# A change to a kernel

A Trainium2 kernel in Tile for eight cores. Each change is traced through the code before it is run; then its result is given, and at the end why.

## The inputs

From the reference program:

~~~python
D_MODEL = 1024
BATCH = 1
SEQ = 256
DEPTH = 2
GRID_W = 64
CTX_LEN = 256
N_HEADS = D_MODEL // 128
HEAD_DIM = 64
V_DIM = 2 * HEAD_DIM
QK_WIDTH = N_HEADS * 2 * HEAD_DIM
V_WIDTH = N_HEADS * V_DIM
F_GROUPS = 4
F_WIDTH = D_MODEL // 2
F_GROUP_DIM = F_WIDTH // F_GROUPS
IN_WIDTH = 2 * QK_WIDTH + V_WIDTH + F_WIDTH
Q_BLOCK = 128
ROPE_THETA = 10000.0
ROPE_AXIS_DIM = HEAD_DIM // 2
ROPE_HALF = ROPE_AXIS_DIM // 2
ATTN_SCALE = HEAD_DIM ** -0.5
N_EXPERTS = 16
N_GROUPS = 4
EXPERTS_PER_GROUP = N_EXPERTS // N_GROUPS
TOP_K = 2
D_EXPERT = D_MODEL // 2
EPS = 1e-6
kernel_name = "hybrid_diffattn_fourier_groupmoe_dit"
_drawn_inputs = setup_float32
def setup_float32(seed: int = 0) -> dict:
    key = jax.random.key(0)
    ks = jax.random.split(key, 24)
    f32 = jnp.float32
    L, D = DEPTH, D_MODEL
    nrm = lambda k, shape, s: jax.random.normal(k, shape, f32) * s
    return {
        "x": nrm(ks[0], (BATCH, SEQ, D), 1.0),
        "c": nrm(ks[1], (BATCH, D), 1.0),
        "ctx": nrm(ks[2], (BATCH, CTX_LEN, D), 1.0),
        "c_ctx": nrm(ks[3], (D,), 1.0),
        "w_ada": nrm(ks[4], (L, D, 6 * D), 0.5 * D ** -0.5),
        "b_ada": nrm(ks[5], (L, 6 * D), 0.02),
        "g_norm1": 1.0 + nrm(ks[6], (L, D), 0.02),
        "w_in": nrm(ks[7], (L, D, IN_WIDTH), D ** -0.5),
        "lam_qk": nrm(ks[8], (L, 4, HEAD_DIM), 0.1),
        "g_subln": 1.0 + nrm(ks[9], (L, V_DIM), 0.02),
        "w_attn_out": nrm(ks[10], (L, V_WIDTH, D), V_WIDTH ** -0.5),
        "w_four_out": nrm(ks[11], (L, F_WIDTH, D), F_WIDTH ** -0.5),
        "w_gate": nrm(ks[12], (L, D, 2 * D), D ** -0.5),
        "b_gate": nrm(ks[13], (L, 2 * D), 0.02),
        "w_out": nrm(ks[14], (L, D, D), D ** -0.5),
        "g_norm2": 1.0 + nrm(ks[15], (L, D), 0.02),
        "w_router": nrm(ks[16], (D, N_EXPERTS), D ** -0.5),
        "b_router": nrm(ks[17], (N_EXPERTS,), 0.01),
        "w_e_gate": nrm(ks[18], (L, N_EXPERTS, D, D_EXPERT), D ** -0.5),
        "w_e_up": nrm(ks[19], (L, N_EXPERTS, D, D_EXPERT), D ** -0.5),
        "w_e_down": nrm(ks[20], (L, N_EXPERTS, D_EXPERT, D), D_EXPERT ** -0.5),
        "g_final": 1.0 + nrm(ks[21], (D,), 0.02),
    }
def setup_float32(seed=0):
    import zlib
    import numpy as np
    out = dict(_drawn_inputs(seed))
    spreads = {}
    factors = {'g_norm1': 4.028, 'lam_qk': 3.019, 'g_subln': 3.098, 'b_gate': 4.179, 'g_final': 2.75}
    for name, (base, spread) in spreads.items():
        noise = np.random.default_rng([zlib.crc32(name.encode()), seed]).standard_normal(out[name].shape)
        drawn = base * np.exp(spread * noise) if base else spread * noise
        out[name] = __import__('jax').numpy.asarray(drawn.astype(out[name].dtype))
    for name, factor in factors.items():
        out[name] = (out[name] * factor).astype(out[name].dtype)
    return out
def setup_inputs():
    return {k: jnp.asarray(v).astype(jnp.bfloat16) for k, v in setup_float32(0).items()}
~~~

## The kernel

This version passes the check below. Parts that the changes do not touch are left out, as marked.

~~~python
import math
import numpy as np
import concourse.bass as bass
import concourse.tile as tile
from concourse import mybir
bf = mybir.dt.bfloat16
f32 = mybir.dt.float32
hp = mybir.dt.float16
ALU = mybir.AluOpType
ACT = mybir.ActivationFunctionType
AX = mybir.AxisListType
G = [list(range(8))]
R8 = ("core_a", "core_b", "hbm")
EPS = 1e-6
CAPS = (128, 80)
def input_shard_spec():
    return {
        "c": (None, R8),
        "x": (None, None, R8),
        "ctx": (None, None, R8),
        "g_norm1": (None, R8),
        "g_norm2": (None, R8),
# ... lines 23 to 33 left out
def host_tables():
# ... lines 35 to 37 left out
    C = np.zeros((128, 256), np.float32)
    S = np.zeros((128, 256), np.float32)
# ... lines 40 to 44 left out
        S[p] = np.sin(ang[:, ax, i]) * (-1.0 if half == 0 else 1.0)
# ... lines 46 to 49 left out
    CF, SF = np.cos(th) / math.sqrt(128), np.sin(th) / math.sqrt(128)
# ... lines 51 to 54 left out
    CL, SL = (np.cos(ph) / 16).astype(np.float32), (-np.sin(ph) / 16).astype(np.float32)
    L = np.stack([CL.reshape(2, 128, 256), SL.reshape(2, 128, 256)], 0).transpose(2, 1, 0, 3)
# ... lines 57 to 68 left out
def kernel(tc, ins, outs):
    nc = tc.nc
    import ml_dtypes
    C, S, perm, dft, L, tri, tie, iot, iotcol = host_tables()
# ... lines 73 to 83 left out
    with (
        tc.tile_pool(name="w", bufs=1) as W,
        tc.tile_pool(name="act", bufs=1) as A,
        tc.tile_pool(name="tmp", bufs=2) as T,
        tc.psum_pool(name="ps", bufs=1) as PS,
    ):
        def mm(shape, dt=f32):
            return PS.tile(shape, dt, name="mm", tag="mm", bufs=6)
        def tp(shape, dt=hp):
            return PS.tile(shape, dt, name="tp", tag="tp", bufs=2)
        def big(shape, nm, dt=hp):
            return A.tile(shape, dt, name=nm, tag="big", bufs=2)
        def t1(shape, nm, dt=hp):
            return T.tile(shape, dt, name=nm, tag="t1", bufs=4)
        def t2(shape, nm, dt=f32):
            return T.tile(shape, dt, name=nm, tag="t2", bufs=3)
        V, SC, GP, PE = nc.vector, nc.scalar, nc.gpsimd, nc.tensor
        cT = A.tile([128, 2], bf, name="cT")
        nc.sync.dma_start(out=cT[:, 0:1], in_=ins["c_ctx"].rearrange("(p o) -> p o", o=1))
        nc.sync.dma_start(out=cT[:, 1:2], in_=ins["c"].rearrange("o p -> p o"))
        xs = A.tile([128, 4, 128], bf, name="xs")
        ident = A.tile([128, 128], bf, name="ident")
        gn1 = A.tile([128, 2], bf, name="gn1")
        nc.scalar.dma_start(out=xs[:, 0:2, :], in_=ins["ctx"][0].rearrange("(t p) d -> p t d", p=128))
        nc.scalar.dma_start(out=xs[:, 2:4, :], in_=ins["x"][0].rearrange("(t p) d -> p t d", p=128))
        wada = [W.tile([128, 6144], bf, name="wada0", tag="wada")]
# ... lines 110 to 112 left out
        win = [W.tile([128, 8, 512], bf, name="win0", tag="win")]
        wgt = [W.tile([128, 8, 256], bf, name="wgt0", tag="wgt")]
        wao = [W.tile([128, 8, 128], bf, name=f"wao{l}") for l in range(2)]
        w4 = [W.tile([128, 8, 128], bf, name=f"w4{l}") for l in range(2)]
        wo = [W.tile([128, 8, 128], bf, name=f"wo{l}") for l in range(2)]
        weg = [W.tile([128, 2, 8, 512], bf, name=f"weg{l}", tag="weg", bufs=1) for l in range(1)]
        weu = [W.tile([128, 2, 8, 512], bf, name=f"weu{l}", tag="weu", bufs=1) for l in range(1)]
        wed = [W.tile([128, 2, 4, 1024], bf, name=f"wed{l}", tag="wed", bufs=1) for l in range(1)]
        def load_in(l, D, part=("qk", "vf")):
            src = ins["w_in"][l].rearrange("(k p) n -> p k n", p=128)
            if "qk" in part:
                for j in (1, 0):
                    D(win[l][:, :, j * 128:(j + 1) * 128], src[:, :, bass.ds(pid * 128 + j * 1024, 128)])
            if "vf" in part:
                D(win[l][:, :, 384:512], src[:, :, bass.ds((pid // 2) * 128 + 3072, 128)])
                D(win[l][:, :, 256:384], src[:, :, bass.ds(pid * 128 + 2048, 128)])
        def load_gate(l, D):
            src = ins["w_gate"][l].rearrange("(k p) n -> p k n", p=128)
            D(wgt[l][:, :, 0:128], src[:, :, own])
            D(wgt[l][:, :, 128:256], src[:, :, bass.ds(pid * 128 + 1024, 128)])
        def load_rest(l, D):
            D(wao[l][:], ins["w_attn_out"][l].rearrange("(k p) n -> p k n", p=128))
            s4 = ins["w_four_out"][l].rearrange("(k p) n -> p k n", p=64)
            D(w4[l][0:64], s4)
            D(w4[l][64:128], s4)
            D(wo[l][:], ins["w_out"][l].rearrange("(k p) n -> p k n", p=128))
        def load_down(l, D, e, n):
            c = slice(n * 512, (n + 1) * 512)
            D(wed[l][:, e, :, c], ins["w_e_down"][l, e].rearrange("(k p) n -> p k n", p=128)[:, :, c])
        def load_gate_up(l, D, e):
            D(weg[l][:, e], ins["w_e_gate"][l, e].rearrange("(k p) n -> p k n", p=128))
        def load_up(l, D, e):
            load_gate_up(l, D, e)
            D(weu[l][:, e], ins["w_e_up"][l, e].rearrange("(k p) n -> p k n", p=128))
        def load_down(l, D, e):
            D(wed[l][:, e], ins["w_e_down"][l, e].rearrange("(k p) n -> p k n", p=128))
        def hold(dma, trig):
            tc.add_manual_dep(dma.ins, trig.ins.name, mybir.DependencyInfo(mybir.DependencyClass.Sync, mybir.DependencyReason.DATA), reason="yields to what comes first")
            return dma
        probes = A.tile([1, 16], hp, name="probes")
        probed = []
        def arrived(ap):
            i = len(probed)
            probed.append(nc.sync.dma_start(out=probes[0:1, i:i + 1], in_=ap))
            trig = probed[-1]
            def load(out, src):
                d = nc.sync.dma_start(out=out, in_=src)
                tc.add_manual_dep(d.ins, trig.ins.name, mybir.DependencyInfo(mybir.DependencyClass.NoSync, mybir.DependencyReason.DATA), reason="queued behind")
            return load
        def behind(op, name):
            tc.add_manual_dep(op.ins, name, mybir.DependencyInfo(mybir.DependencyClass.NoSync, mybir.DependencyReason.DATA), reason="queued behind")
        def held(trig):
            return lambda out, src: hold(nc.sync.dma_start(out=out, in_=src), trig)
        k16 = A.tile([128, 128 + 1024 + 128 + 1152], hp, name="k16")
        k32 = A.tile([128, 512 + 16 + 9], f32, name="k32")
# ... lines 168 to 172 left out
        def weights1b(D):
            wgt.append(W.tile([128, 8, 256], bf, name="wgt1", tag="wgt"))
            load_gate(1, D)
            load_rest(1, D)
            weg.append(W.tile([128, 2, 8, 512], bf, name="weg1", tag="weg", bufs=1))
            weu.append(W.tile([128, 2, 8, 512], bf, name="weu1", tag="weu", bufs=1))
            wed.append(W.tile([128, 2, 4, 1024], bf, name="wed1", tag="wed", bufs=1))
            load_up(1, D, 0)
            load_down(1, D, 0)
        def small(name, shape, src, dt=bf):
            t = A.tile(shape, dt, name=name)
            nc.gpsimd.dma_start(out=t[:], in_=src)
            return t
        bgt = A.tile([128, 2, 2], bf, name="bgt")
        bada = A.tile([128, 2, 6], bf, name="bada")
# ... lines 188 to 198 left out
        wrf = A.tile([128, 16], f32, name="wrf")
        brf = A.tile([128, 16], f32, name="brf")
        nlam = A.tile([128, 2], f32, name="nlam")
        gs = A.tile([128, 2], f32, name="gs")
        bgh = A.tile([128, 2, 2], f32, name="bgh")
        g32 = A.tile([128, 1], f32, name="g32")
        def small_math(trig):
# ... lines 206 to 210 left out
            ls = A.tile([128, 4], f32, name="ls")
# ... lines 212 to 219 left out
        onesh = A.tile([128, 128], hp, name="onesh")
        V.memset(onesh[:], 1.0)
        vpid = nc.vector.partition_id()
        onesf = A.tile([128, 1], f32, name="onesf")
        V.memset(onesf[:], 1.0)
        identh = A.tile([128, 128], hp, name="identh")
        V.tensor_copy(identh[:], ident[:])
        mhalf = A.tile([128, 4], f32, name="mhalf")
        V.memset(mhalf[:], -0.5)
        shrz = A.tile([128, 8, 128], hp, name="shrz")
        GP.memset(shrz[:], 0.0)
        indz = A.tile([128, 2, 128], hp, name="indz")
        GP.memset(indz[:], 0.0)
        th = T.tile([128, 2], f32, name="th")
        SC.activation(th[:], cT[:], ACT.Tanh, scale=0.5)
        V.tensor_scalar(th[:], th[:], 0.5, 0.5, ALU.mult, ALU.add)
        sT = A.tile([128, 2], bf, name="sT")
        V.tensor_tensor(sT[:], th[:], cT[:], ALU.mult)
        def allgather(out_ap, in_ap, pattern, kind="repeat"):
            with tc.collective(replica_groups=G, shared_outs=[out_ap], sems=1) as cc:
                (recv,) = cc.sems
                inc = cc.remote_dma_broadcast_einops(out_ap, in_ap, remote_sem=recv, **{kind: pattern})
                sent = list(nc.all_instructions())[-1]
                cc.wait_inc(recv, inc, acquire=[out_ap])
            return sent
        def ada_send(l, chunks, tag):
            n = len(chunks)
            psr = mm([128, n * 16])
            for i, j in enumerate(chunks):
                for s in range(8):
                    c0 = i * 16 + s * 2
                    PE.matmul(psr[:, c0:c0 + 2], lhsT=wada[l][:, j * 1024 + s * 128:j * 1024 + (s + 1) * 128], rhs=sT[:], start=True, stop=True)
            snd = A.tile([128, 8, n, 2], f32, name="snd" + tag)
            done = V.tensor_copy(snd[:].rearrange("p s j t -> p j s t"), psr[:].rearrange("p (j s t) -> p j s t", j=n, s=8))
            if tag == "0":
                load_in(0, held(done), ("qk",))
            rcv = A.tile([128, 8, n * 2], f32, name="rcv" + tag)
            allgather(rcv[:], snd[:].rearrange("p s j t -> p s (j t)"), "R p S f -> S p R f", kind="rearrange")
            return l, chunks, tag, rcv
        def ada_recv(l, chunks, tag, rcv, after=None):
            n = len(chunks)
            m = A.tile([128, n, 2], f32, name="mada" + tag)
            red = V.tensor_reduce(m[:].rearrange("p j t -> p (j t)"), rcv[:].rearrange("p r f -> p f r"), AX.X, ALU.add)
            if after is not None:
                hold(red, after)
            V.tensor_tensor(m[:], m[:], bada[:, l, chunks[0]:chunks[0] + n].unsqueeze(2).broadcast_to([128, n, 2]), ALU.add)
            return {j: m[:, i] for i, j in enumerate(chunks)}
        def scale_of(sc, g, nm):
            a = A.tile([128, 2], f32, name=nm)
            V.tensor_scalar(a[:], sc, 1.0, g, ALU.add, ALU.mult)
            return a
        wvu = [A.tile([128, 8, 256], hp, name=f"wvu{l}", tag="wvu", bufs=1) for l in range(1)]
        def fold_turn(l, name):
            if l:
                wvu.append(A.tile([128, 8, 256], hp, name="wvu1", tag="wvu", bufs=1))
            SC.copy(wvu[l][:, :, 0:128], win[l][:, :, 256:384])
            wts = []
            for k in range(0, 8, 4):
                pt = tp([128, 4, 128], bf)
                for i in range(4):
                    t = PE.transpose(pt[:, i], win[l][:, k + i, 384:512], ident[:])
                    if name is not None:
                        behind(t, name)
                wt = t1([128, 4, 128], "wt", bf)
                SC.copy(wt[:], pt[:])
                wts.append(wt)
            return wts
        def fold_dft(l, wts, name):
            for k, wt in zip((0, 4), wts):
                pu = mm([128, 4, 128])
                for i in range(4):
                    d = PE.matmul(pu[:, i], lhsT=wt[:, i], rhs=dftc[:], start=True, stop=True)
                    if name is not None:
                        behind(d, name)
                V.tensor_copy(wvu[l][:, k:k + 4, 128:256], pu[:])
        xT = A.tile([128, 512], f32, name="xT")
        pt = tp([128, 512], bf)
        for t in range(4):
            PE.transpose(pt[:, t * 128:(t + 1) * 128], xs[:, t], ident[:])
        V.tensor_copy(xT[:], pt[:])
        def sumsq(xT_ap, n, dst):
            sq = t2([128, n], "sq")
            SC.activation(sq[:], xT_ap, ACT.Square)
            for t in range(n // 128):
                PE.matmul(dst(t), lhsT=sq[:, t * 128:(t + 1) * 128], rhs=onesf[:], start=True, stop=True)
        def rstd_of(ss, nt, nm, after=None):
            rc = A.tile([128, nt], f32, name="rc" + nm)
            V.tensor_scalar(rc[:], ss, 1.0 / 1024, EPS, ALU.mult, ALU.add)
            done = GP.tensor_tensor(rc[:], rc[:], mhalf[:, 0:nt], ALU.pow)
            if after is not None:
                behind(done, after.name)
            return rc
        def rstd_send(xT_ap, n, nm):
            nt = n // 128
            p1 = mm([128, nt])
            sumsq(xT_ap, n, lambda t: p1[:, t:t + 1])
            s1 = A.tile([128, nt], f32, name="s1" + nm, tag="s1")
            V.tensor_copy(s1[:], p1[:])
            s8 = A.tile([128, 8, nt], f32, name="s8" + nm, tag="s8")
            allgather(s8[:], s1[:], "R p f -> S p R f")
            return s8, nt, nm
        def rstd_recv(s8, nt, nm, after=None):
            ss = A.tile([128, nt], f32, name="ss" + nm)
            V.tensor_reduce(ss[:], s8[:].rearrange("p r f -> p f r"), AX.X, ALU.add)
            return rstd_of(ss[:], nt, nm, after)
        def rstd(xT_ap, n, nm):
            return rstd_recv(*rstd_send(xT_ap, n, nm))
        def rows(rc, nt, nm):
            rh = A.tile([128, nt], bf, name="rh" + nm, tag="rh")
            V.tensor_copy(rh[:], rc[:])
            rl = A.tile([128, nt], bf, name="rl" + nm, tag="rl")
            V.tensor_tensor(rl[:], rc[:], rh[:], ALU.subtract)
            rb = mm([128, nt * 128])
            for t in range(nt):
                for part in (rh, rl):
                    PE.matmul(rb[:, t * 128:(t + 1) * 128], lhsT=part[:, t:t + 1].broadcast_to([128, 128]), rhs=ident[:], start=part is rh, stop=part is rl)
            return rb
        def inverse(rc, nt, nm):
            ri = A.tile([128, nt], f32, name="ri" + nm)
            V.reciprocal(ri[:], rc[:])
            return ri
        def spread(rc, nm):
            rb = rows(rc, 4, nm)
            rs_ = A.tile([128, 512], f32, name="rbs" + nm, tag="rbs")
            SC.copy(rs_[:], rb[:])
            return rs_, inverse(rc, 4, nm)
        def norm1_first(a, sh, xr):
            h32 = t2([128, 512], "h32")
            hi = A.tile([128, 512], hp, name="hi0", tag="hhi")
# ... lines 349 to 357 left out
            lo = A.tile([128, 512], hp, name="lo0", tag="hlo")
# ... lines 359 to 363 left out
            D = arrived((hia[0:1, 0, 0:1]))
            D(k16[:], t_c16[:])
            D(k32[:], t_c32[:])
            D = arrived((loa[0:1, 0, 0:1]))
# ... lines 368 to 371 left out
        def shift_cols(sh, nm):
            sp4 = A.tile([128, 4], hp, name="sp4" + nm)
            V.tensor_copy(sp4[:, 0:2], sh)
            V.tensor_tensor(sp4[:, 2:4], sh, sp4[:, 0:2], ALU.subtract)
            out = A.tile([128, 8, 4], hp, name="shc" + nm)
            allgather(out[:], sp4[:], "R p f -> S p R f")
            return out
        def shift_rows(sh, nm):
            sh16 = A.tile([128, 2], hp, name="sh16" + nm)
            V.tensor_copy(sh16[:], sh)
            pt = tp([2, 128])
            PE.transpose(pt[:], sh16[:], identh[:])
            st = A.tile([2, 128], hp, name="str" + nm)
            V.tensor_copy(st[:], pt[:])
            allgather(shrz[0:2], st[:], "R p f -> S p R f")
        def scaled(xv, a, rbs, streams, nm):
            ua = t2([128, 256 * len(streams)], nm)
            for i, s in enumerate(streams):
                c = slice(i * 256, (i + 1) * 256)
                V.scalar_tensor_tensor(ua[:, c], xv[:, c], a[:, s:s + 1], rbs[:, s * 256:(s + 1) * 256], ALU.mult, ALU.mult)
            return ua
        def norm1_next(a, rbs, rinv):
            ua = scaled(xT[:], a, rbs, [0, 1], "ua")
            hi = A.tile([128, 512], hp, name="hi1", tag="hhi")
            SC.copy(hi[:], ua[:])
            lo = A.tile([128, 512], hp, name="lo1", tag="hlo")
            V.tensor_tensor(lo[:], ua[:], hi[:], ALU.subtract)
            hia = big([128, 8, 512], "hia")
            allgather(hia[:], hi[:], "R p f -> S p R f")
            rc = rstd(xT[:], 512, "n11")
            loa = big([128, 8, 512], "loa")
            allgather(loa[:], lo[:], "R p f -> S p R f")
            weights1b(arrived((loa[0:1, 0, 0:1])))
            return hia, loa, rc
        def layer(l, hT, loT, adas, rbs, rinv, rc1=None, shc=None):
            last = l == 1
            Tn = 256 if last else 512
            lo = 512 - Tn
            streams = [1] if last else [0, 1]
            if last:
                fold_dft(l, fold_turn(l, None), None)
            kp = mm([128, 512])
            for k in range(8):
                last_k = PE.matmul(kp[:], lhsT=win[l][:, k, 128:256], rhs=hT[:, k, :], start=k == 0, stop=False)
            if not last:
                wts = fold_turn(l, last_k.ins.name)
            qp = mm([128, Tn])
            for k in range(8):
                last_hi = PE.matmul(qp[:], lhsT=win[l][:, k, 0:128], rhs=hT[:, k, lo:512], start=k == 0, stop=False)
            if last:
                rho = A.tile([128, 4], f32, name="rho1")
                V.tensor_tensor(rho[:], rc1[:], rinv[:], ALU.mult)
            if not last:
                fold_dft(l, wts, last_hi.ins.name)
            vb = A.tile([128, 4, 256], hp, name=f"vb{l}", tag="vb")
            if last:
                wsp = mm([128, 2, 4])
                for j in range(2):
                    for k in range(8):
                        PE.matmul(wsp[:, j], lhsT=win[l][:, k, j * 128:(j + 1) * 128], rhs=shc[:, k], start=k == 0, stop=k == 7)
                ws4 = A.tile([128, 2, 4], f32, name="ws4")
                V.tensor_copy(ws4[:], wsp[:])
                wsh = A.tile([128, 2, 2], f32, name="wsh")
                V.tensor_tensor(wsh[:], ws4[:, :, 0:2], ws4[:, :, 2:4], ALU.add)
                shv = []
                for s in range(2):
                    n = 256 if s else 128
                    sv = mm([128, n])
                    for k in range(8):
                        PE.matmul(sv[:], lhsT=shc[:, k, s:s + 1].broadcast_to([128, 128]), rhs=wvu[l][:, k, 0:n], start=k == 0, stop=k == 7)
                    shv.append(A.tile([128, n], f32, name=f"shv{s}"))
                    SC.copy(shv[s][:], sv[:])
                rb = rows(rho, 4, "rho1")
                rhob = A.tile([128, 512], f32, name="rhob")
                SC.copy(rhob[:], rb[:])
            for t in range(4):
                n = 128 if (last and t < 2) else 256
                vp = mm([128, n])
                for k in range(8):
                    PE.matmul(vp[:], lhsT=hT[:, k, t * 128:(t + 1) * 128], rhs=wvu[l][:, k, 0:n], start=k == 0, stop=k == 7)
                if last:
                    V.scalar_tensor_tensor(vb[:, t, 0:n], vp[:], rho[:, t:t + 1], shv[t // 2][:, 0:n], ALU.mult, ALU.add)
                else:
                    (SC.copy if t % 2 else V.tensor_copy)(vb[:, t, 0:n], vp[:])
            for k in range(8):
                PE.matmul(kp[:], lhsT=win[l][:, k, 128:256], rhs=loT[:, k, :], start=False, stop=k == 7)
            for k in range(8):
                last_lo = PE.matmul(qp[:], lhsT=win[l][:, k, 0:128], rhs=loT[:, k, lo:512], start=False, stop=k == 7)
            gt = A.tile([128, 2, Tn], hp, name=f"gt{l}", tag="gt")
            def gates(js=(0, 1)):
                for j in js:
                    gp = mm([128, Tn])
                    for k in range(8):
                        PE.matmul(gp[:], lhsT=wgt[l][:, k, j * 128:(j + 1) * 128], rhs=hT[:, k, lo:512], start=k == 0, stop=k == 7)
                    if last:
                        gsp = mm([128, 2])
                        for k in range(8):
                            PE.matmul(gsp[:], lhsT=wgt[l][:, k, j * 128:(j + 1) * 128], rhs=shc[:, k, 1:4:2], start=k == 0, stop=k == 7)
                        gsb = A.tile([128, 2], f32, name=f"gsb{j}")
                        V.tensor_scalar(gsb[:], gsp[:], 0.5, None, ALU.mult)
                        V.tensor_tensor(gsb[:, 0:1], gsb[:, 0:1], gsb[:, 1:2], ALU.add)
                        V.tensor_tensor(gsb[:, 0:1], gsb[:, 0:1], bgh[:, l, j:j + 1], ALU.add)
                        gr_ = t2([128, Tn], "gr_")
                        V.tensor_tensor(gr_[:], gp[:], rhob[:, lo:512], ALU.mult)
                        SC.activation(gt[:, j], gr_[:], ACT.Tanh, bias=gsb[:, 0:1], scale=0.5)
                    else:
                        SC.activation(gt[:, j], gp[:], ACT.Tanh, bias=bgh[:, l, j:j + 1], scale=0.5)
            qk = {}
            for nm, ps_, o in (("k", kp, 0), ("q", qp, lo)):
                hi = A.tile([128, 512], hp, name=nm + "hi", tag=nm + "hi")
                low = A.tile([128, 512], hp, name=nm + "lo", tag=nm + "lo")
                n = 512 - o
                r2 = t1([128, 256], "r2", f32)
                if last:
                    sc_ = wsh[:, 0 if nm == "q" else 1]
                    kr = t2([128, 512], "kr")
                    V.tensor_tensor(kr[:, o:512], ps_[:], rhob[:, o:512], ALU.mult)
                    for i in range(o // 256, 2):
                        c = slice(i * 256, (i + 1) * 256)
                        SC.activation(hi[:, c], kr[:, c], ACT.Identity, bias=sc_[:, i:i + 1])
                        V.scalar_tensor_tensor(low[:, c], kr[:, c], sc_[:, i:i + 1], hi[:, c], ALU.add, ALU.subtract)
                    V.scalar_tensor_tensor(r2[:], kr[:, 256:512], sc_[:, 1:2], ropc, ALU.add, ALU.mult)
                else:
                    SC.copy(hi[:, o:512], ps_[:])
                    V.tensor_tensor(low[:, o:512], ps_[:], hi[:, o:512], ALU.subtract)
                    V.tensor_tensor(r2[:], ps_[:, n - 256:n], ropc, ALU.mult)
                rp = mm([128, 256])
                PE.matmul(rp[:], lhsT=permt, rhs=hi[:, 256:512], start=True, stop=False)
                PE.matmul(rp[:], lhsT=permt, rhs=low[:, 256:512], start=False, stop=True)
                r1 = t1([128, 256], "r1", f32)
# ... lines 502 to 506 left out
                if not last:
                    if nm == "k":
                        hold(V.tensor_scalar(bgh[:], bgt[:], 0.5, None, ALU.mult), last_lo)
                        ada_in = ada_send(0, [2, 3, 4, 5], "0b")
                        gates([0])
                    else:
                        gates([1])
                        small_math(turned)
            (khi, klo), (qhi, qlo) = qk["k"], qk["q"]
            oz = A.tile([128, Tn], hp, name=f"oz{l}", tag="oz")
            zp = mm([128, Tn // 2])
            for hf in range(2):
                s = 1 if last else hf
                for i in range(4):
                    tt, cs = i // 2, i % 2
                    c0 = hf * 128 if last else 0
                    w = 128 if last else 256
                    PE.matmul(zp[64 * hf:64 * hf + 64, :], lhsT=vb[:, 2 * s + tt, 128 + 64 * cs:192 + 64 * cs],
                              rhs=seq[:, tt, cs, c0:c0 + w], start=i == 0, stop=i == 3)
            zs = A.tile([128, Tn // 2], hp, name=f"zs{l}", tag="zs")
            SC.copy(zs[:], zp[:])
            za = A.tile([128, 8, Tn // 2], hp, name=f"za{l}", tag="za")
            allgather(za[:], zs[:], "R p f -> S p R f")
            if not last:
                wada.append(W.tile([128, 6144], bf, name="wada1", tag="wada"))
                arrived(za[0:1, 0, 0:1])(wada[1][:], ins["w_ada"][1])
            def scores(qt):
                nk = 512 if qt >= 2 else 256
                sm = T.tile([128, 2], f32, name="sm", bufs=4)
                p = T.tile([128, 2, 512], hp, name="p", tag="p", bufs=3)
                for m in range(2):
                    sp = mm([128, nk])
                    mr, qc = slice(64 * m, 64 * m + 64), slice(qt * 128, (qt + 1) * 128)
                    PE.matmul(sp[:], lhsT=qhi[mr, qc], rhs=khi[mr, 0:nk], start=True, stop=False)
                    PE.matmul(sp[:], lhsT=qhi[mr, qc], rhs=klo[mr, 0:nk], start=False, stop=False)
                    PE.matmul(sp[:], lhsT=qlo[mr, qc], rhs=khi[mr, 0:nk], start=False, stop=True)
                    mx = T.tile([128, 1], f32, name="mx", tag=f"mx{m}", bufs=3)
                    V.tensor_reduce(mx[:], sp[:], AX.X, ALU.max)
                    V.tensor_scalar(mx[:], mx[:], -0.125, None, ALU.mult)
                    SC.activation(p[:, m, 0:nk], sp[:], ACT.Exp, bias=mx[:], scale=0.125, accum_out=sm[:, m:m + 1])
                return qt, nk, sm, p
            def values(qt, nk, sm, p, so, es):
                cf = T.tile([128, 1], f32, name="cf", bufs=3)
# ... lines 550 to 553 left out
                V.scalar_tensor_tensor(es[:, qt % 2:qt % 2 + 1], sm[:, 0:1], EPS, sm[:, 0:1], ALU.mult, ALU.mult)
                pt = tp([128, nk])
                for j in range(nk // 128):
                    PE.transpose(pt[:, j * 128:(j + 1) * 128], a[:, j * 128:(j + 1) * 128], identh[:])
# ... lines 558 to 562 left out
                ob = T.tile([128, 128], f32, name="ob")
                SC.activation(ob[:], op[:], ACT.Square, scale=128 ** -0.5, accum_out=so[:, qt % 2:qt % 2 + 1])
                return op
            def normed(so, es, ops):
                first = GP.tensor_tensor(so[:], so[:], es[:], ALU.add)
                GP.tensor_tensor(so[:], so[:], mhalf[:, 0:2], ALU.pow)
                ons = []
                for j, op in enumerate(ops):
                    on = T.tile([128, 128], hp, name="on")
                    V.tensor_scalar(on[:], op[:], so[:, j:j + 1], None, ALU.mult)
                    ons.append(on)
                return first, ons
            def close(qt, on):
                po = tp([128, 128])
                PE.transpose(po[:], on[:], identh[:])
                V.tensor_scalar(oz[:, qt * 128 - lo:(qt + 1) * 128 - lo], po[:], gs[:, l:l + 1], None, ALU.mult)
            nt = Tn // 128
            ns = len(streams)
            mt = A.tile([128, Tn], hp, name=f"mt{l}", tag="mt")
            m2 = t1([128, Tn], "m2")
            oas, mtas = {}, {}
            def send_o(i):
                oas[i] = A.tile([128, 8, 256], hp, name=f"oa{l}{i}", tag="half", bufs=2)
                return allgather(oas[i][:], oz[:, i * 256:(i + 1) * 256], "R p f -> S p R f")
            def four():
                w = Tn // 2
                yf = [mm([128, w]), mm([128, w])]
                for hf in range(2):
                    for r in range(8):
                        PE.matmul(yf[hf][:], lhsT=w4[l][64 * hf:64 * hf + 64, r], rhs=za[64 * hf:64 * hf + 64, r], start=r == 0, stop=r == 7)
                for hf in range(2):
                    c = slice(hf * w, (hf + 1) * w)
                    V.scalar_tensor_tensor(m2[:, c], gt[:, 1, c], 1.0, yf[hf][:], ALU.add, ALU.mult)
            def merge(i):
                c = slice(i * 256, (i + 1) * 256)
                ya = mm([128, 256])
                for r in range(8):
                    PE.matmul(ya[:], lhsT=wao[l][:, r], rhs=oas[i][:, r], start=r == 0, stop=r == 7)
                m1 = t1([128, 256], "m1")
                V.scalar_tensor_tensor(m1[:], gt[:, 0, c], 1.0, ya[:], ALU.add, ALU.mult)
                done = V.tensor_tensor(mt[:, c], m1[:], m2[:, c], ALU.add)
                mtas[i] = A.tile([128, 8, 256], hp, name=f"mta{l}{i}", tag="half", bufs=2)
                allgather(mtas[i][:], mt[:, c], "R p f -> S p R f")
                return done
            qts = list(range(lo // 128, 4))
            n, st, ops, ons = len(qts), {}, {}, {}
            sent = None
            for i in range(n + 3):
                if i < n:
                    st[i] = scores(qts[i])
                j = i - 2
                if 0 <= j < n:
                    if j % 2 == 0:
                        so = T.tile([128, 2], f32, name="so")
                        es = T.tile([128, 2], f32, name="es")
                    ops[j] = values(*st[j], so, es)
                    if j % 2:
                        first, ons[j // 2] = normed(so, es, [ops[j - 1], ops[j]])
                        if sent is not None:
                            behind(first, sent.name)
                j = i - 3
                if 0 <= j < n and j % 2 == 1:
                    close(qts[j - 1], ons[j // 2][0])
                    close(qts[j], ons[j // 2][1])
                    sent = send_o(j // 2)
                    if not last and j == 1:
                        load_gate_up(l, arrived(oas[0][0:1, 0, 0:1]), 0)
            if last:
                gates()
            four()
            mdone = merge(0)
            if not last:
                ada_in1 = ada_send(1, [0, 1, 2, 3, 4, 5], "1")
                adas[0].update(ada_recv(*ada_in, after=mdone))
            ada = adas[l]
            a2 = scale_of(ada[4], gn2[:, l:l + 1], f"a2{l}")
            ga1 = A.tile([128, 2], f32, name=f"ga1h{l}", tag="ga1h")
            V.tensor_scalar(ga1[:], ada[2], 0.5, None, ALU.mult)
            cap = CAPS[l]
            xv = xT[:, lo:512]
            lgp = [None]
            h2 = A.tile([128, Tn], hp, name=f"h2{l}", tag="hhi")
            h2l = A.tile([128, Tn], hp, name=f"h2l{l}", tag="hlo")
            def finish_up(i):
                s, c = streams[i], slice(i * 256, (i + 1) * 256)
                up = mm([128, 256])
                for r in range(8):
                    PE.matmul(up[:], lhsT=wo[l][:, r], rhs=mtas[i][:, r], start=r == 0, stop=r == 7)
                V.scalar_tensor_tensor(xv[:, c], up[:], ga1[:, s:s + 1], xv[:, c], ALU.mult, ALU.add)
            def finish(i):
                s, c = streams[i], slice(i * 256, (i + 1) * 256)
                if lgp[0] is None:
                    lgp[0] = mm([128, nt, 17])
                sumsq(xv[:, c], 256, lambda t: lgp[0][:, 2 * i + t, 16:17])
                ua = t2([128, 256], "ua2")
                V.scalar_tensor_tensor(ua[:], xv[:, c], a2[:, s:s + 1], rbs[:, s * 256:(s + 1) * 256], ALU.mult, ALU.mult)
                SC.copy(h2[:, c], ua[:])
                V.tensor_tensor(h2l[:, c], ua[:], h2[:, c], ALU.subtract)
                for t in range(2 * i, 2 * i + 2):
                    for part in (h2, h2l):
                        PE.matmul(lgp[0][:, t, 0:16], lhsT=part[:, t * 128:(t + 1) * 128], rhs=wrb[:], start=part is h2, stop=part is h2l)
            if not last:
                merge(1)
            finish_up(0)
            if not last:
                finish(0)
            sw = A.tile([128, ns * 16], f32, name=f"sw{l}")
# ... lines 670 to 673 left out
            swa = A.tile([128, 8, ns * 16], f32, name=f"swa{l}", tag="swa")
            allgather(swa[:], sw[:], "R p f -> S p R f")
            shift_rows(ada[3], f"h2{l}")
            swr = A.tile([128, ns * 16], f32, name=f"swr{l}")
            if not last:
                finish_up(1)
            finish(ns - 1)
            F = nt * 17
            lgs = A.tile([128, F], f32, name=f"lgs{l}", tag="lgs")
            V.tensor_copy(lgs[:], lgp[0][:].rearrange("p t e -> p (t e)"))
            lga = A.tile([128, 8, F], f32, name=f"lga{l}", tag="lga")
            allgather(lga[:], lgs[:], "R p f -> S p R f")
            ph = tp([128, nt, 128])
            for t in range(nt):
                PE.transpose(ph[:, t], h2[:, t * 128:(t + 1) * 128], identh[:])
            V.tensor_reduce(swr[:], swa[:].rearrange("p r f -> p f r"), AX.X, ALU.add)
            hn = A.tile([128, nt, 128], hp, name=f"hn{l}", tag="hn")
# ... lines 691 to 693 left out
            D = arrived((hna[0:1, 0, 0, 0:1]))
# ... lines 695 to 700 left out
            if not last:
                win.append(W.tile([128, 8, 512], bf, name="win1", tag="win"))
                load_in(1, D)
            lgr = A.tile([128, F], f32, name=f"lgr{l}", tag="lgr")
# ... lines 705 to 710 left out
            lg = A.tile([128, nt, 16], f32, name=f"lg{l}", tag="lg")
# ... lines 712 to 714 left out
            aff = A.tile([128, nt, 16], f32, name=f"aff{l}", tag="aff")
            SC.activation(aff[:], lg[:], ACT.Tanh, scale=0.5)
            ng = nt * 4
            sel = A.tile([128, ng, 4], f32, name=f"sel{l}", tag="sel")
            V.tensor_tensor(sel[:].rearrange("p (t g) e -> p t (g e)", t=nt), aff[:], brf[:].unsqueeze(1).broadcast_to([128, nt, 16]), ALU.add)
            hi2 = T.tile([128, ng, 2], f32, name="hi2")
            lo2 = T.tile([128, ng, 2], f32, name="lo2")
            V.tensor_tensor(hi2[:], sel[:, :, 0:2], sel[:, :, 2:4], ALU.max)
            V.tensor_tensor(lo2[:], sel[:, :, 0:2], sel[:, :, 2:4], ALU.min)
            sum2 = T.tile([128, ng, 2], f32, name="sum2")
            top2 = T.tile([128, ng, 1], f32, name="top2")
            low2 = T.tile([128, ng, 1], f32, name="low2")
            gsx = T.tile([128, ng, 1], f32, name="gsx")
# ... lines 728 to 734 left out
            gmax = T.tile([128, nt, 1], f32, name="gmax")
            gs4 = gsx[:].rearrange("p (t g) o -> p t (g o)", g=4)
            V.tensor_reduce(gmax[:], gs4, AX.X, ALU.max)
            ing = T.tile([128, ng, 1], f32, name="ing")
            V.tensor_tensor(ing[:].rearrange("p (t g) o -> p t (g o)", g=4), gs4, gmax[:].broadcast_to([128, nt, 4]), ALU.is_equal)
            msk = A.tile([128, ng, 4], f32, name=f"msk{l}", tag="msk")
            V.tensor_tensor(msk[:], sel[:], top2[:].broadcast_to([128, ng, 4]), ALU.is_ge)
            mkh = A.tile([128, nt, 16], hp, name=f"mkh{l}", tag="mkh")
# ... lines 743 to 749 left out
            kown = A.tile([128, nt, 2], f32, name=f"kown{l}", tag="kown")
            V.scalar_tensor_tensor(kown[:], mkh[:, :, own2], -1024.0, pos[:, :, own2], ALU.mult, ALU.add)
            rho2 = A.tile([128, nt], f32, name=f"rho2{l}")
            GP.tensor_tensor(rho2[:], rc2[:], rinv[:, 4 - nt:4], ALU.mult)
            keyh = A.tile([128, nt, 16], hp, name=f"keyh{l}", tag="keyh")
            gate = A.tile([128, nt, 16], f32, name=f"gate{l}", tag="gate")
            wsum = T.tile([128, nt, 1], f32, name="wsum")
            gownt = A.tile([128, nt, 2], hp, name=f"gown{l}", tag="gown")
            ncol = A.tile([2, 2], f32, name=f"ncol{l}")
            def streams_of_slots(after):
                if last:
                    hold(V.memset(ncol[:], 0.0), after)
                else:
                    pn = mm([128, 16])
                    for t in range(2):
                        PE.matmul(pn[:], lhsT=onesh[:], rhs=mkh[:, t], start=t == 0, stop=t == 1)
                    hold(V.tensor_scalar(ncol[:], pn[0:2, own2], sgn2, None, ALU.mult), after)
            def weights(after):
                hold(V.tensor_scalar(aff[:], aff[:], 0.5, 0.5, ALU.mult, ALU.add), after)
                V.tensor_tensor(gate[:], mkh[:], aff[:], ALU.mult)
                V.tensor_reduce(wsum[:], gate[:], AX.X, ALU.add)
                V.tensor_tensor(wsum[:], wsum[:], rho2[:].unsqueeze(2), ALU.mult)
                V.reciprocal(wsum[:], wsum[:])
                V.tensor_tensor(gownt[:], gate[:, :, own2], wsum[:].broadcast_to([128, nt, 2]), ALU.mult)
            cnt = A.tile([128, 1], f32, name=f"cnt{l}", tag="cnt")
            cnti = A.tile([128, 1], mybir.dt.int32, name=f"cnti{l}", tag="cnti")
            def late(after):
                hold(V.scalar_tensor_tensor(keyh[:], mkh[:], -1024.0, pos[:], ALU.mult, ALU.add), after)
                pc = mm([128, 16])
                for t in range(nt):
                    count = PE.matmul(pc[:], lhsT=onesh[:], rhs=mkh[:, t], start=t == 0, stop=t == nt - 1)
                    if t == 0:
                        hold(count, after)
                V.tensor_reduce(cnt[:], pc[:], AX.X, ALU.max)
                V.tensor_copy(cnti[:], cnt[:])
            def moe_pass(p):
                S = A.tile([128, nt, 2, cap], hp, name=f"S{l}{p}", tag="vb")
# ... lines 787 to 796 left out
                xg = A.tile([128, 8, 2, cap], hp, name=f"xg{l}{p}", tag="za")
# ... lines 798 to 810 left out
                gsl = A.tile([cap, 2], f32, name=f"gsl{l}{p}", tag="gsl")
                V.tensor_scalar(gsl[:], pgs[:], 0.5, None, ALU.mult)
                SG = A.tile([128, 16, Tn], hp, name=f"SG{l}{p}", tag="SG")
                yrs = {}
                hes = {}
                def expand(e):
                    he = T.tile([128, 4, cap], hp, name="he")
# ... lines 818 to 831 left out
                def contract(e):
                    yn = T.tile([cap, 8, 128], hp, name="yn")
# ... lines 834 to 842 left out
                    yrs[e] = T.tile([cap, 8, 128], hp, name="yr")
                    allgather(yrs[e][:], yn[:], "R p S f -> S p R f", kind="rearrange")
                nr = 8 // nt
                def slots(e, groups):
                    for g_ in groups:
                        bc = tp([128, nr, nt, 128])
                        for i in range(nr):
                            for t in range(nt):
                                ee = 2 * (g_ * nr + i) + e
                                behind(PE.transpose(bc[:, i, t], keyh[:, t, ee:ee + 1].broadcast_to([128, 128]), identh[:]), shut[e])
                        sg = SG[:].rearrange("p (r two) n -> p two r n", two=2)[:, e, g_ * nr:(g_ + 1) * nr]
                        V.tensor_scalar(sg, bc[:].rearrange("p r t n -> p r (t n)"), iotc[:, l, p:p + 1], None, ALU.is_equal)
# ... lines 855 to 882 left out
        def final(rbs, rinv):
            xv = xT[:, 256:512]
            fo = A.tile([128, 256], hp, name="fo")
# ... lines 886 to 890 left out
            fn = A.tile([128, 256], hp, name="fn")
# ... lines 892 to 895 left out
            rhof = A.tile([128, 2], f32, name="rhof")
            V.tensor_tensor(rhof[:], rcf[:], rinv[:, 2:4], ALU.mult)
            fr = W.tile([128, 2, 8, 128], bf, name="fr", tag="wgt")
# ... lines 899 to 903 left out
        rc0 = rstd(xT[:], 512, "n10")
# ... lines 905 to 908 left out
        hia, loa = norm1_first(a1, ada0[0], xr0)
        rbs = A.tile([128, 512], f32, name="rbsA", tag="rbs")
        SC.copy(rbs[:], rb0[:])
        adas = [ada0]
        rbs, rinv, shc = layer(0, hia, loa, adas, rbs, inverse(rc0, 4, "A"))
        a1 = scale_of(adas[1][1], gn1[:, 1:2], "a11")
        hia, loa, rc1 = norm1_next(a1, rbs, rinv)
        layer(1, hia, loa, adas, rbs, rinv, rc1, shc)
~~~

## The check

Each version is built for the chip and then run in the instruction-level simulator with its race detector on. The run must end, and the outputs must be finite and agree with the reference within bounds. A version can fail by a data race, a semaphore race, a deadlock, NaN or inf, wrong values, a read of memory that it has not written, or a refusal by the build. The simulator fills memory that was never written with NaN and refuses most reads of bytes that still belong to an earlier tile. Tile gives a tile its slot at its first write; tiles of one tag take their slots in the order in which the code first writes them, while other ready work may be reordered; a deadlock over slots is found when the kernel is built. The race detector takes semaphore waits and drains, with what follows from them, as order. Queue order serves between TensorE's matmuls and transposes, except in the row-tile case below; on another engine it does not order a compute instruction's write after an earlier compute instruction's read, whatever the distance. It also counts as data races, when nothing orders them, two engines on one PSUM bank and 32-partition quadrant, reads included; two matmuls from different row tiles of one tiling mode into one bank and quadrant; and two Pool instructions in which different Q7 cores both read or both write the same 16 partitions, the cores being counted from each operand's start partition. A wait on an engine's compute instruction covers its earlier compute instructions. Most reads of SBUF or PSUM bytes last written under another tensor's name are refused, padding included.

## Change 1, to the kernel above

~~~diff
--- before.py
+++ after.py
@@ -151,6 +151,7 @@
             return dma
         probes = A.tile([1, 16], hp, name="probes")
         probed = []
+        hcopy, reduced = [], []
         def arrived(ap):
             i = len(probed)
             probed.append(nc.sync.dma_start(out=probes[0:1, i:i + 1], in_=ap))
@@ -178,7 +179,6 @@
             weu.append(W.tile([128, 2, 8, 512], bf, name="weu1", tag="weu", bufs=1))
             wed.append(W.tile([128, 2, 4, 1024], bf, name="wed1", tag="wed", bufs=1))
             load_up(1, D, 0)
-            load_down(1, D, 0)
         def small(name, shape, src, dt=bf):
             t = A.tile(shape, dt, name=name)
             nc.gpsimd.dma_start(out=t[:], in_=src)
@@ -281,7 +281,9 @@
                     if name is not None:
                         behind(t, name)
                 wt = t1([128, 4, 128], "wt", bf)
-                SC.copy(wt[:], pt[:])
+                turned = SC.copy(wt[:], pt[:])
+                if l:
+                    behind(turned, hcopy[-1].ins.name)
                 wts.append(wt)
             return wts
         def fold_dft(l, wts, name):
@@ -320,7 +322,7 @@
             return s8, nt, nm
         def rstd_recv(s8, nt, nm, after=None):
             ss = A.tile([128, nt], f32, name="ss" + nm)
-            V.tensor_reduce(ss[:], s8[:].rearrange("p r f -> p f r"), AX.X, ALU.add)
+            reduced.append(V.tensor_reduce(ss[:], s8[:].rearrange("p r f -> p f r"), AX.X, ALU.add))
             return rstd_of(ss[:], nt, nm, after)
         def rstd(xT_ap, n, nm):
             return rstd_recv(*rstd_send(xT_ap, n, nm))
@@ -393,14 +395,17 @@
         def norm1_next(a, rbs, rinv):
             ua = scaled(xT[:], a, rbs, [0, 1], "ua")
             hi = A.tile([128, 512], hp, name="hi1", tag="hhi")
-            SC.copy(hi[:], ua[:])
+            for i in range(2):
+                c = slice(i * 256, (i + 1) * 256)
+                hcopy.append(SC.copy(hi[:, c], ua[:, c]))
             lo = A.tile([128, 512], hp, name="lo1", tag="hlo")
             V.tensor_tensor(lo[:], ua[:], hi[:], ALU.subtract)
             hia = big([128, 8, 512], "hia")
             allgather(hia[:], hi[:], "R p f -> S p R f")
-            rc = rstd(xT[:], 512, "n11")
+            sent = rstd_send(xT[:], 512, "n11")
             loa = big([128, 8, 512], "loa")
-            allgather(loa[:], lo[:], "R p f -> S p R f")
+            lsent = allgather(loa[:], lo[:], "R p f -> S p R f")
+            rc = rstd_recv(*sent, lsent)
             weights1b(arrived((loa[0:1, 0, 0:1])))
             return hia, loa, rc
         def layer(l, hT, loT, adas, rbs, rinv, rc1=None, shc=None):
@@ -430,7 +435,7 @@
                     for k in range(8):
                         PE.matmul(wsp[:, j], lhsT=win[l][:, k, j * 128:(j + 1) * 128], rhs=shc[:, k], start=k == 0, stop=k == 7)
                 ws4 = A.tile([128, 2, 4], f32, name="ws4")
-                V.tensor_copy(ws4[:], wsp[:])
+                behind(V.tensor_copy(ws4[:], wsp[:]), reduced[-1].ins.name)
                 wsh = A.tile([128, 2, 2], f32, name="wsh")
                 V.tensor_tensor(wsh[:], ws4[:, :, 0:2], ws4[:, :, 2:4], ALU.add)
                 shv = []
@@ -458,24 +463,28 @@
             for k in range(8):
                 last_lo = PE.matmul(qp[:], lhsT=win[l][:, k, 0:128], rhs=loT[:, k, lo:512], start=False, stop=k == 7)
             gt = A.tile([128, 2, Tn], hp, name=f"gt{l}", tag="gt")
-            def gates(js=(0, 1)):
+            def gate_mm(j, gp, gsp=None):
+                for k in range(8):
+                    PE.matmul(gp, lhsT=wgt[l][:, k, j * 128:(j + 1) * 128], rhs=hT[:, k, lo:512], start=k == 0, stop=k == 7)
+                if last:
+                    for k in range(8):
+                        PE.matmul(gsp, lhsT=wgt[l][:, k, j * 128:(j + 1) * 128], rhs=shc[:, k, 1:4:2], start=k == 0, stop=k == 7)
+            def gate_post(j, gp, gsp=None):
+                if last:
+                    gsb = A.tile([128, 2], f32, name=f"gsb{j}")
+                    V.tensor_scalar(gsb[:], gsp, 0.5, None, ALU.mult)
+                    V.tensor_tensor(gsb[:, 0:1], gsb[:, 0:1], gsb[:, 1:2], ALU.add)
+                    V.tensor_tensor(gsb[:, 0:1], gsb[:, 0:1], bgh[:, l, j:j + 1], ALU.add)
+                    gr_ = t2([128, Tn], "gr_")
+                    V.tensor_tensor(gr_[:], gp, rhob[:, lo:512], ALU.mult)
+                    SC.activation(gt[:, j], gr_[:], ACT.Tanh, bias=gsb[:, 0:1], scale=0.5)
+                else:
+                    SC.activation(gt[:, j], gp, ACT.Tanh, bias=bgh[:, l, j:j + 1], scale=0.5)
+            def gates(js):
                 for j in js:
                     gp = mm([128, Tn])
-                    for k in range(8):
-                        PE.matmul(gp[:], lhsT=wgt[l][:, k, j * 128:(j + 1) * 128], rhs=hT[:, k, lo:512], start=k == 0, stop=k == 7)
-                    if last:
-                        gsp = mm([128, 2])
-                        for k in range(8):
-                            PE.matmul(gsp[:], lhsT=wgt[l][:, k, j * 128:(j + 1) * 128], rhs=shc[:, k, 1:4:2], start=k == 0, stop=k == 7)
-                        gsb = A.tile([128, 2], f32, name=f"gsb{j}")
-                        V.tensor_scalar(gsb[:], gsp[:], 0.5, None, ALU.mult)
-                        V.tensor_tensor(gsb[:, 0:1], gsb[:, 0:1], gsb[:, 1:2], ALU.add)
-                        V.tensor_tensor(gsb[:, 0:1], gsb[:, 0:1], bgh[:, l, j:j + 1], ALU.add)
-                        gr_ = t2([128, Tn], "gr_")
-                        V.tensor_tensor(gr_[:], gp[:], rhob[:, lo:512], ALU.mult)
-                        SC.activation(gt[:, j], gr_[:], ACT.Tanh, bias=gsb[:, 0:1], scale=0.5)
-                    else:
-                        SC.activation(gt[:, j], gp[:], ACT.Tanh, bias=bgh[:, l, j:j + 1], scale=0.5)
+                    gate_mm(j, gp[:])
+                    gate_post(j, gp[:])
             qk = {}
             for nm, ps_, o in (("k", kp, 0), ("q", qp, lo)):
                 hi = A.tile([128, 512], hp, name=nm + "hi", tag=nm + "hi")
@@ -530,6 +539,8 @@
             if not last:
                 wada.append(W.tile([128, 6144], bf, name="wada1", tag="wada"))
                 arrived(za[0:1, 0, 0:1])(wada[1][:], ins["w_ada"][1])
+            else:
+                load_down(1, arrived(za[0:1, 0, 0:1]), 0)
             def scores(qt):
                 nk = 512 if qt >= 2 else 256
                 sm = T.tile([128, 2], f32, name="sm", bufs=4)
@@ -584,15 +595,15 @@
             def send_o(i):
                 oas[i] = A.tile([128, 8, 256], hp, name=f"oa{l}{i}", tag="half", bufs=2)
                 return allgather(oas[i][:], oz[:, i * 256:(i + 1) * 256], "R p f -> S p R f")
-            def four():
-                w = Tn // 2
-                yf = [mm([128, w]), mm([128, w])]
-                for hf in range(2):
-                    for r in range(8):
-                        PE.matmul(yf[hf][:], lhsT=w4[l][64 * hf:64 * hf + 64, r], rhs=za[64 * hf:64 * hf + 64, r], start=r == 0, stop=r == 7)
+            w = Tn // 2
+            def four_mm(yf):
+                for r in range(8):
+                    for hf in range(2):
+                        PE.matmul(yf[hf][:, 0:w], lhsT=w4[l][64 * hf:64 * hf + 64, r], rhs=za[64 * hf:64 * hf + 64, r], start=r == 0, stop=r == 7)
+            def four_post(yf):
                 for hf in range(2):
                     c = slice(hf * w, (hf + 1) * w)
-                    V.scalar_tensor_tensor(m2[:, c], gt[:, 1, c], 1.0, yf[hf][:], ALU.add, ALU.mult)
+                    V.scalar_tensor_tensor(m2[:, c], gt[:, 1, c], 1.0, yf[hf][:, 0:w], ALU.add, ALU.mult)
             def merge(i):
                 c = slice(i * 256, (i + 1) * 256)
                 ya = mm([128, 256])
@@ -610,6 +621,14 @@
             for i in range(n + 3):
                 if i < n:
                     st[i] = scores(qts[i])
+                if i == n - 1 and last:
+                    gpt, yft = mm([128, 2, Tn]), [mm([128, w + 4]), mm([128, w])]
+                    for j in range(2):
+                        gate_mm(j, gpt[:, j], yft[0][:, w + 2 * j:w + 2 * j + 2])
+                    four_mm(yft)
+                if i == 2 and not last:
+                    yft = [mm([128, w]), mm([128, w])]
+                    four_mm(yft)
                 j = i - 2
                 if 0 <= j < n:
                     if j % 2 == 0:
@@ -620,6 +639,11 @@
                         first, ons[j // 2] = normed(so, es, [ops[j - 1], ops[j]])
                         if sent is not None:
                             behind(first, sent.name)
+                    if j == 1:
+                        if last:
+                            for g_ in range(2):
+                                gate_post(g_, gpt[:, g_], yft[0][:, w + 2 * g_:w + 2 * g_ + 2])
+                        four_post(yft)
                 j = i - 3
                 if 0 <= j < n and j % 2 == 1:
                     close(qts[j - 1], ons[j // 2][0])
@@ -627,12 +651,8 @@
                     sent = send_o(j // 2)
                     if not last and j == 1:
                         load_gate_up(l, arrived(oas[0][0:1, 0, 0:1]), 0)
-            if last:
-                gates()
-            four()
             mdone = merge(0)
             if not last:
-                ada_in1 = ada_send(1, [0, 1, 2, 3, 4, 5], "1")
                 adas[0].update(ada_recv(*ada_in, after=mdone))
             ada = adas[l]
             a2 = scale_of(ada[4], gn2[:, l:l + 1], f"a2{l}")
@@ -663,6 +683,7 @@
                         PE.matmul(lgp[0][:, t, 0:16], lhsT=part[:, t * 128:(t + 1) * 128], rhs=wrb[:], start=part is h2, stop=part is h2l)
             if not last:
                 merge(1)
+                ada_in1 = ada_send(1, [0, 1, 2, 3, 4, 5], "1")
             finish_up(0)
             if not last:
                 finish(0)
~~~

### Trace

1. The hunks, in order.
   - `hcopy, reduced = [], []`: Python lists only.
   - `weights1b` loses `load_down(1, D, 0)`, the load of `wed[1][:, 0]`.
   - `fold_turn`: for l=1 the ACT copies get a NoSync edge to the last `hcopy`.
   - `rstd_recv` records its reduce.
   - `norm1_next`: the `hi` copy is cut into two halves. The rstd is split, so its receive follows the `loa` gather and the Pool `pow` is queued behind `lsent`.
   - `ws4` copy gets a NoSync edge to the reduce.
   - `gates` is split into `gate_mm` and `gate_post`.
   - Layer 1 loads `wed[1][:, 0]` behind a probe of `za`.
   - `four` is split; hf becomes the inner loop.
   - The score loop gets the gate and Fourier matmuls (tag "mm", 6 slots) and their post-processing, which first writes `m2` (tag "t1").
   - The trailing `gates()` and `four()` go.
   - `ada_send(1, ...)` moves behind `merge(1)`.

2. Is `wed[1]` still written before it is read, and does the list entry exist? `wed.append(...)` stays in `weights1b`, which `norm1_next` calls before `layer(1, ...)`. The new `load_down(1, arrived(za[0:1, 0, 0:1]), 0)` writes expert 0 of the tile, all four k and 1024 columns, before layer 1's MoE code. The second `def load_down(l, D, e)` is the binding one and takes three arguments, as given. The slot of tag "wed" (bufs=1) is freed by layer 0's MoE reads, all earlier in the code. The expert 1 load sits in left-out lines that the diff does not touch.

3. Probe index: the printed calls are hia, loa, za0, oas0, hna0, loa1, the new za1 and hna1. The new one has index 6, inside 16 columns. It copies one hp element of `za`, which the gather's `acquire=[out_ap]` covers. The load is on the same sync queue and has no data tie to the probe, so NoSync is enough for it. Left-out lines may hold more probes; the printed eight leave eight columns.

4. Do the new NoSync edges close a cycle?
   - `turned` is ACT, `hcopy[-1]` is ACT. `hcopy` gets two entries in `norm1_next`, and `fold_turn(1, None)` runs after it in `layer(1)`; layer 0 skips the edge by `if l:`. `hi` depends on `ua`, `xT`, `a1`, none of which needs layer 1's `tp` or `wt` tiles.
   - The name `turned` is local to `fold_turn`; `small_math(turned)` in `layer` resolves in `layer`, whose own assignment must be in the left-out lines.
   - `ws4` copy and the reduce are both VectorE. At that point `reduced[-1]` is n11's, which waits only for `s8`.
   - `rstd_recv(*sent, lsent)` unpacks `(s8, nt, nm)` and passes an instruction; `rstd_of` uses `after.name`, matching `sent = list(nc.all_instructions())[-1]`. The `loa` gather needs `lo` and a "big" slot, and neither needs `rc`. No cycle.

5. Split `hi`: columns 0:256 and 256:512 of both `hi` and `ua` are covered, and the subtract and gather read all 512. `ua` is [128, 512] since two streams are passed. Nothing remains unwritten.

6. Is `s8` overwritten before the late reduce? Tag "s8" has one slot in pool A; the next user comes after `rstd_recv` in the code. `loa` uses tag "big". The reduce still reads `s8` after its own wait.

7. Zero regions of the shared banks in layer 1 (Tn=256, w=128). `gpt` is [128, 2, 256] fp32, 2048 bytes, one bank. `yft[0]` is 132 columns: 0:128 Fourier, 128:130 and 130:132 the `gsp` pair.
   - Issue order: gp0 k=0..7, gsp0 k=0..7, gp1, gsp1, then r=0..7 for hf 0 and 1.
   - gp1's `start` clears the bits of gp0's bank, but gp0 has already finished its eight matmuls. The Trainium skill's PSUM page says `first_mm` clears bits and leaves data. gsp1's start and the Fourier r=0 start likewise meet only finished groups.
   - Within `four_mm` two groups are open at once: `yf[0]` and `yf[1]`. They are different tiles, and each slot is padded to a bank, so the r=0 start of hf=1 clears another bank. In layer 0 both are [128, 256], again two tiles.

8. Do row tiles collide? hf=0 reads partitions 0:64, hf=1 reads 64:128, so the pair run from different row tiles and may overlap. Their outputs are in different banks; the PSUM page's hazard is one bank and quadrant. `yft[0]` also receives K=128 matmuls from `gate_mm`, which use all rows; that is the full-array mode rather than another row tile of the 64-row mode, and only row tile 0 of the latter writes that bank. `yft[1]` has only row tile 64. Reused slots carry a release that waits for the earlier tile's readers, and those waited for its matmuls.

9. Engines on one bank: `gate_post` reads `gpt` and `gsp` with VectorE alone, and the tanh reads SBUF `gr_`. `four_post` reads `yft` by VectorE. All are after the final PE write to the tile, by Tile's tracking. Each VectorE instruction has one PSUM tensor: `gp` with `rhob`, `yf` with `gt`.

10. Do six "mm" slots suffice?
   - Layer 0, n=4: at i=2, scores(2) takes two, then `yft` takes two held, and values(0) gives op0. At i=3 scores(3) takes two, then op1. Held at most: yft 2 + op0 + sp 2 + op1 = 6, assuming `op` is the one "mm" tile of left-out `values`. The sp tiles free through reduce and Exp; p's fourth use waits for values(0), which is earlier and needs nothing later. If `values` took one more, the sp tiles would still free on their own.
   - i=3 then runs `normed`, frees both ops, and `four_post` frees `yft`. At i=4 and 5 only op2 and op3.
   - Layer 1, n=2: i=0 and i=1 take two sp each; at i=1 gpt, yft0, yft1; i=2 op0; i=3 op1. Long-held: 5 of 6. The sp tiles are older and free independently. No cycle.

11. Loop variables: `j` of `for j in range(2)` is reassigned by `j = i - 2` right after. `w = Tn // 2` replaces the earlier `w = 128 if last else 256`, whose use is over. `j == 1` occurs once per layer, after the i==2 or i==n-1 matmuls.

12. Inputs of the earlier work. `za` is gathered before the loop; its send does not depend on scores, so PE waiting for it cannot block a peer. `w4[0]` and `wgt[0]` have no load between the new place and the old one in printed code; `w4[1]` and `wgt[1]` come from `weights1b`. `shc`, `rhob` and `bgh` precede. In layer 0 `gt[:, 1]` comes from `gates([1])`; in layer 1 `gate_post` writes both halves before `four_post`. Every call of `gates` left passes `js`.

13. `m2` now takes its "t1" slot earlier and holds it to the last merge: one of four, with `m1` next to it, and at most short-lived tiles of `values`. `gr_` rotates through three "t2" slots.

14. Moved `ada_send(1)`: `wada[1]` is appended and loaded before; `psr` is one slot, freed by its copy; `ada_in1` is still set before `finish_up(0)`, and no printed line between the old and new place reads it. Its reader is in left-out MoE lines. All cores reorder the gather alike.

15. Weighing: no fault follows from any step. The riskiest new access is the sharing of `yft[0]`'s bank between `gsp` and the Fourier sums; it is closed by the order `gate_mm(j, ...)` before `four_mm(yft)`, each `gsp` group being complete before the next `start`. Next comes the slot count of step 10, which just reaches six. The forecast is that the version will pass.

Verdict before the run: it passes the check (chance of passing: 85 in 100).

### Result

The version passed the check.

## Why change 1 passed

A near version failed with a data race:

~~~text
concourse.bass_interp.WorkerRaceCondition: Worker process crashed during simulation: 1 (exit code 1), 2 (exit code 1), 3 (exit code 1), 4 (exit code 1), 5 (exit code 1), 6 (exit code 1), 7 (exit code 1), 8 (exit code 1)
[cut]
~~~

From that version to this one:

~~~diff
--- before.py
+++ after.py
@@ -598,11 +598,11 @@
             w = Tn // 2
             def four_mm(yf):
-                for hf in range(2):
-                    for r in range(8):
-                        PE.matmul(yf[:, hf, 0:w], lhsT=w4[l][64 * hf:64 * hf + 64, r], rhs=za[64 * hf:64 * hf + 64, r], start=r == 0, stop=r == 7)
+                for r in range(8):
+                    for hf in range(2):
+                        PE.matmul(yf[hf][:, 0:w], lhsT=w4[l][64 * hf:64 * hf + 64, r], rhs=za[64 * hf:64 * hf + 64, r], start=r == 0, stop=r == 7)
             def four_post(yf):
                 for hf in range(2):
                     c = slice(hf * w, (hf + 1) * w)
-                    V.scalar_tensor_tensor(m2[:, c], gt[:, 1, c], 1.0, yf[:, hf, 0:w], ALU.add, ALU.mult)
+                    V.scalar_tensor_tensor(m2[:, c], gt[:, 1, c], 1.0, yf[hf][:, 0:w], ALU.add, ALU.mult)
             def merge(i):
                 c = slice(i * 256, (i + 1) * 256)
@@ -623,10 +623,10 @@
                     st[i] = scores(qts[i])
                 if i == n - 1 and last:
-                    gpt, yft = mm([128, 2, Tn]), mm([128, 2, w + 2])
+                    gpt, yft = mm([128, 2, Tn]), [mm([128, w + 4]), mm([128, w])]
                     for j in range(2):
-                        gate_mm(j, gpt[:, j], yft[:, j, w:w + 2])
+                        gate_mm(j, gpt[:, j], yft[0][:, w + 2 * j:w + 2 * j + 2])
                     four_mm(yft)
                 if i == 2 and not last:
-                    yft = mm([128, 2, w])
+                    yft = [mm([128, w]), mm([128, w])]
                     four_mm(yft)
                 j = i - 2
@@ -643,5 +643,5 @@
                         if last:
                             for g_ in range(2):
-                                gate_post(g_, gpt[:, g_], yft[:, g_, w:w + 2])
+                                gate_post(g_, gpt[:, g_], yft[0][:, w + 2 * g_:w + 2 * g_ + 2])
                         four_post(yft)
                 j = i - 3
~~~

The place most easily broken is the Fourier sum. In `four_mm`, hf=0 multiplies partitions 0:64 and hf=1 partitions 64:128, so the two streams are different row tiles, each writing all 128 output partitions.

The check's rule decides: queue order serves between TensorE instructions except across row tiles, and two row tiles of one tiling mode in one bank and quadrant are a race. The Trainium skill's PSUM page says the same of the chip: software must keep them apart, and a collision gives error 1004 or silently wrong sums.

The passing code keeps them apart by `yft = [mm([128, w]), mm([128, w])]` and, in layer 1, `[mm([128, w + 4]), mm([128, w])]`. PSUM tiles are padded to a bank, so the row tiles never share one.

The near version held both in one tile: `mm([128, 2, w])` is 2 x 256 x 4 = 2048 bytes, and `mm([128, 2, w + 2])` is 2 x 130 x 4 = 1040 bytes, one bank each. Its message, `WorkerRaceCondition`, names no pair; likely it is the last hf=0 matmul against the first of hf=1, in layer 0 first. The kernel before the change was protected by `yf = [mm([128, w]), mm([128, w])]`. Interleaving hf inside r is safe only with those separate banks.

The trace in hindsight. Step 8 decided it: it asked whether the row tiles collide and closed that by "Their outputs are in different banks", with step 7's padding as the ground. Recounted: 132 columns in `yft[0]`, probe index 6, six slots held in layer 0 and five in layer 1.

Step 15 ranked the order of `gsp` and Fourier groups above the row-tile separation, which is what the near version broke.

Step 10 assumed one "mm" tile in `values`, and steps 2, 4, 13 and 14 leaned on left-out lines. The run settles these doubts: no slot deadlock was found, and the full-array matmuls in `yft[0]`'s bank were accepted by the checker.

To carry over. When matmuls whose operands start at partitions 0 and 64 are regrouped or given shared PSUM storage, work out each output's bank and quadrants: different row tiles of one tiling mode that would share a bank and quadrant need separate banks, or a wait or an explicit drain between them, because TensorE queue order does not protect them.
